# A change to a kernel

A Trainium2 kernel in raw Bass. Each change is traced through the code before it is run; then its result is given, and at the end why.

## The inputs

From the reference program:

~~~python
D_MODEL = 1024
BATCH = 1
SEQ = 512
DEPTH = 2
HEAD_DIM = 64
GROUP_HEADS = 4
GROUP_WIDTH = GROUP_HEADS * HEAD_DIM
N_MIXERS = 4
MIX_WIDTH = N_MIXERS * GROUP_WIDTH
DIFF_HALF = HEAD_DIM // 2
MLSTM_CHUNK = 64
MLSTM_CONV = 4
HGRN_KEY = 64
HGRN_CHUNK = 16
NSA_KV_DIM = HEAD_DIM
CMP_LEN = 32
CMP_STRIDE = 16
SEL_BLOCK = 64
SEL_TOPK = 16
WINDOW = 512
Q_BLOCK = 128
N_GROUPS = 4
EXPERTS_PER_GROUP = 8
TOPK_IN_GROUP = 2
D_EXPERT = 256
EPS = 1e-6
NEG_INF = -1e30
LB_FLOOR = 1e-30
F32 = jnp.float32
IN_WIDTHS = (
    GROUP_WIDTH, GROUP_WIDTH, GROUP_WIDTH,
    GROUP_WIDTH, GROUP_WIDTH, GROUP_WIDTH, GROUP_HEADS, GROUP_HEADS, GROUP_WIDTH,
    GROUP_HEADS * HGRN_KEY, GROUP_HEADS * HGRN_KEY, GROUP_WIDTH, GROUP_WIDTH,
    GROUP_WIDTH, 6 * NSA_KV_DIM, 3 * GROUP_HEADS,
)
IN_COLS = sum(IN_WIDTHS)
kernel_name = "hymba_style_diffattn_mlstm_hgrn2_nsa_hmoe"
~~~

The reference program's inputs, by name, type and shape:

~~~text
x: float32 [1, 512, 1024]
norm_mix: float32 [2, 1024]
norm_ffn: float32 [2, 1024]
w_in: float32 [2, 1024, 3476]
w_out: float32 [2, 1024, 1024]
diff_q_gain: float32 [2, 32]
diff_k_gain: float32 [2, 32]
diff_lambda: float32 [2, 4, 32]
diff_sub_gain: float32 [2, 4, 64]
mlstm_conv: float32 [2, 4, 512]
mlstm_gate_bias: float32 [2, 2, 4]
mlstm_out_gain: float32 [2, 4, 64]
hgrn_lower_bounds: float32 [2, 256]
hgrn_out_gain: float32 [2, 4, 64]
nsa_cmp_pos: float32 [2, 2, 32, 64]
nsa_cmp_w1: float32 [2, 2, 2048, 64]
nsa_cmp_w2: float32 [2, 2, 64, 64]
nsa_q_gain: float32 [2, 64]
nsa_k_gain: float32 [2, 3, 64]
nsa_out_gain: float32 [2, 4, 64]
moe_w_group: float32 [2, 1024, 4]
moe_b_group: float32 [2, 4]
moe_w_expert: float32 [2, 1024, 32]
moe_b_expert: float32 [2, 32]
moe_w_gate: float32 [2, 4, 8, 1024, 256]
moe_w_up: float32 [2, 4, 8, 1024, 256]
moe_w_down: float32 [2, 4, 8, 256, 1024]
~~~

## The kernel

This version passes the check below. Parts that the changes do not touch are left out, as marked.

~~~python
import math
from contextlib import ExitStack
import numpy as np
import concourse.bass as bass
from concourse import mybir
F32 = mybir.dt.float32
I32 = mybir.dt.int32
ALU = mybir.AluOpType
ACT = mybir.ActivationFunctionType
AX = mybir.AxisListType
LAYERS, SEQ, DIM = 2, 512, 1024
P = 128
NC = SEQ // P
# ... lines 14 to 18 left out
EPS = 1e-6
NEG = -1e30
CMP_LEN, CMP_STRIDE = 32, 16
NCMP = (SEQ - CMP_LEN) // CMP_STRIDE + 1
# ... lines 23 to 49 left out
C_NM, C_NF, C_CONV, C_POS, C_LB, C_GB, C_QK, C_OG, CW = 0, 8, 16, 32, 64, 68, 70, 75, 83
K_ID, K_LVL, K_CAUS, K_CMPB, K_CMPV, K_SEG, K_IOTA = (
    0, 128, 896, 1024, 1520, 1644, 2156)
K_SLOT, K_BLK, K_THR, K_UP, K_FOLD, K_TOK, K_BASE, K_HALF, K_OOB, K_MASK, K_WAIT, KW_ALL = (
# ... lines 54 to 63 left out
ITERS, COL, UNITS, OUT_OF = [], [], [], []
# ... lines 65 to 77 left out
UNIT_OF = {i: n for n, u in enumerate(UNITS) for i in u}
LAST = [k not in OUT_OF[n + 1:] for n, k in enumerate(OUT_OF)]
# ... lines 80 to 88 left out
TABW = BLOCKS + 4
OUTSIDE = 8192
SECOND = 1024
# ... lines 92 to 98 stand in the diff
    out = []
    for k in range(len(UNITS) + 6):
# ... lines 101 to 115 left out
def psum_plan():
# ... lines 117 to 126 left out
    for l in range(LAYERS):
# ... lines 128 to 132 left out
        for g, parts in enumerate(PROJ):
# ... lines 134 to 187 left out
class Steps:
    def __init__(self, eng, own):
        self.eng, self.own, self.n = eng, own, {}
    def count(self, ins, sem):
        ins.then_inc(sem, 1)
        self.n[id(sem)] = self.n.get(id(sem), 0) + 1
        return self.n[id(sem)]
    def then(self, ins, sem=None):
        sem = self.own if sem is None else sem
        self.eng.wait_ge(sem, self.count(ins, sem))
def build(nc, d, out):
    ctx = ExitStack()
    with ctx:
# ... lines 201 to 204 left out
        X = sb("X", [P, NC, DIM])
        K = sb("K", [P, KW_ALL])
        R = sb("R", [P, RW])
        C = sb("C", [P, CW])
# ... lines 209 to 218 left out
        tok = area(0, [NC, DIM])
# ... lines 220 to 222 left out
        bias = area(29776, [8, 512])
# ... lines 224 to 252 left out
        U = M[:, 2048:4096].rearrange("p (a v i) -> p a v i", a=2, v=HD)
# ... lines 254 to 261 left out
        wdn = [area(a, [2, DIM]) for a in (4096, 10240, 29776, 13392, 35920, 37968, 15440)]
        h2n = area(23632, [2, DIM])
        h2T = area(21584, [KD, 2 * P])
        gi = area(12288, [TABW]).bitcast(I32)
        si = area(12340, [TABW]).bitcast(I32)
# ... lines 267 to 286 left out
        yc = area(25680, [NC, 2 * DIM])
        ident = K[:, K_ID:K_ID + P]
        caus = K[:, K_CAUS:K_CAUS + P]
        index = sb("index", [P, 2, 2], I32)
# ... lines 291 to 293 left out
        def small(*shape):
            n = int(np.prod(shape))
            v = st[:, at_st[0]:at_st[0] + n]
            at_st[0] += n
            if len(shape) == 2:
                v = v.rearrange("p (a b) -> p a b", a=shape[0])
            if len(shape) == 3:
                v = v.rearrange("p (a b c) -> p a b c", a=shape[0], b=shape[1])
            return v
        Hd, posb, Kc, KcT, Vc = small(NCMP), small(2), small(2, HD), small(2, CW32), small(HEADS, HD)
        nmax, psumcol, fac = small(len(ITERS)), small(len(ITERS)), small(len(ITERS))
        ms, rs = small(152), small(152)
        mgain = small(5)
        lam4, lam = small(2), small(1)
        cmx, cfac = small(16), small(16)
        gcol = small(2, NC, HEADS)
        mden = small(NC)
# ... lines 311 to 316 stand in the diff
        rx = (rx0, rx1)
        group_logits = Hv.rearrange("p c (g e) -> p c g e", g=GROUPS)
        rank, blk, quot = (small(2 * NC) for _ in range(3))
        ebf = small(TABW)
        which = small(2 * NC)
        wait = small(TABW)[0:1, :].bitcast(I32)
        oblk8 = small(2 * NC, EXPERTS)
        tmp = oblk8[:, 0:HEADS, :].rearrange("p a b -> p (a b)")
# ... lines 325 to 331 stand in the diff
        full = [sem(f"bank_full{i}") for i in range(8)]
# ... lines 333 to 337 left out
        moe = [{n: sem(f"{n}_{l}") for n in """tr_full tr_copied gu_full silu_done act_ready turned_full actT_ready
            y_full y_copied gather0 gather1 scatter0 scatter1 gather_index scatter_index""".split()
                + [f"{n}{i}" for n in ("gu_in", "dn_in") for i in range(RING)]}
               for l in range(LAYERS)]
        h_rows = nc.dram_tensor("h_rows", (2 * SEQ, 512), F32, kind="Internal").ap()
        m_rows = nc.dram_tensor("m_rows", (HEADS, SEQ), F32, kind="Internal").ap()
        x_rows = nc.dram_tensor("x_rows", (SEQ, DIM), F32, kind="Internal").ap()
# ... lines 345 to 350 left out
        def filled(ins, key):
            ins.then_inc(full[at[key][0]], 1)
# ... lines 353 to 356 left out
        def release(ins, key):
            ins.then_inc(free[at[key][0]], 1)
# ... lines 359 to 361 left out
        def x_ready(eng, l, c=NC - 1):
            if l:
                eng.wait_ge(s["x_new"], NC * (l - 1) + c + 1)
            else:
                eng.wait_ge(x_in[c], 16)
        def out_done(eng, l, u):
            if LAST[u]:
                ready(eng, (l,) + OUT_OF[u])
            else:
                eng.wait_ge(s["o_done"], INNER[-1] * l + INNER[u])
        def y_columns(v, m):
            a = (104, 120, 80, 136)[m]
            return v[:, a:a + 16].rearrange("p (c h) -> p c h", c=NC)
        def pairs(eng, l):
            eng.wait_ge(s["count_ready"], l + 1)
            return eng.value_load(ebt[0:1, BLOCKS:BLOCKS + 1], min_val=1, max_val=(BLOCKS - PEEL) // 2)
        def gathered(e, u):
            return 16 * (e // 2 + 1) if isinstance(e, int) else e * 8 + (16 - 8 * u)
        def slot(e, u):
            return e % RING if isinstance(e, int) else PEEL % RING + u
# ... lines 382 to 408 left out
        def _(sp):
            for c in range(NC):
                sp.dma_start(X[:, c, :], d["x"][P * c:P * (c + 1), :]).then_inc(x_in[c], 16)
# ... lines 412 to 456 left out
            def park(l):
                for c in range(NC):
                    for j in range(2):
                        copied(sp, (l, "wo", c, j))
                    sp.dma_start(x_rows[P * c:P * (c + 1), :], X[:, c, :]).then_inc(s["x_out"], 16)
# ... lines 462 to 473 left out
            def load_experts(l):
# ... lines 475 to 481 left out
                with sp.Fori(0, more) as turn:
                    for u in range(2):
                        e = turn * 2 + (PEEL + u)
                        x = bass.ds(sp.value_load(ebt[0:1, bass.ds(e, 1)], min_val=0, max_val=EXPERTS - 1), 1)
                        emptied = sp.value_load(wait[0:1, bass.ds(e, 1)], min_val=PEEL - RING + 1, max_val=BLOCKS)
                        gate_up(l, e, u, x, emptied)
                        down(l, e, u, x, emptied)
                sp.wait_ge(m["y_full"], PEEL - 4)
                if l + 1 < LAYERS:
                    load_in(l + 1, 0)
                sp.wait_ge(m["gu_full"], PEEL)
                sp.dma_start(X[:, :, :], x_rows.rearrange("(c p) n -> p c n", p=P)).then_inc(s["x_back"], 16)
                sp.wait_ge(m["tr_copied"], more * 2 + (PEEL + 1))
                if l + 1 < LAYERS:
                    load_parameters(l + 1)
                for u in range(2):
                    sp.wait_ge(m[f"scatter{u}"], more * 16 + 8 * PEEL)
# ... lines 499 to 537 left out
            for c in range(NC):
                x_ready(sp, LAYERS, c)
                sp.dma_start(out[P * c:P * (c + 1), :], X[:, c, :]).then_inc(s["out_done"], 16)
            sp.wait_ge(s["out_done"], 16 * NC)
        @block.tensor
        def _(pe):
# ... lines 544 to 551 left out
            def input_turned(l, c):
                pe.wait_ge(s["h_ready"], NC * l + c + 1)
# ... lines 554 to 600 left out
            def compress_keys(l):
                t = take(pe, (l, "ck"))
                pe.wait_ge(s["ck_n"], l + 1)
# ... lines 604 to 613 left out
            def attend(l):
                prob = scratch(l)
                for kind, i in attention_order():
                    if kind == "cp":
                        pe.wait_ge(s["cs_p"], l + 1)
# ... lines 619 to 628 left out
                    elif kind == "T":
                        u = UNITS[i]
                        if len(u) == 2:
                            pe.wait_ge(s["mixed"], MIXED[-1] * l + MIXED[i])
                        else:
                            pe.wait_ge(s["exp_done"], len(ITERS) * l + u[0] + 1)
                        for j in range(ITERS[u[0]][1] + 1):
                            last = pe.transpose(t[:, j * P:(j + 1) * P], prob[:, u[0] % RUN, j * P:(j + 1) * P], ident)
                    elif kind == "O":
# ... lines 638 to 648 left out
                        else:
                            last.then_inc(s["o_done"], 1)
# ... lines 651 to 787 left out
            def experts(l):
# ... lines 789 to 799 left out
                def down(e, u, n):
                    static = isinstance(e, int)
# ... lines 802 to 813 left out
                def step(e, u, n):
                    static = isinstance(e, int)
# ... lines 816 to 844 left out
                pe.wait_ge(m["gather1"], more * 16 + (8 * PEEL + 16))
            pe.wait_ge(s["const_in"], 16)
            for l in range(LAYERS):
# ... lines 848 to 899 left out
                pe.wait_ge(s["qkn_ready"], l + 1)
# ... lines 901 to 946 left out
        def _(pool):
            last_h_row, last_y_row = pool.to_reg(2 * SEQ - 1), pool.to_reg(4 * SEQ - 1)
            for l in range(LAYERS):
# ... lines 950 to 956 left out
                def column(table, i, e, u, sig, n):
                    pool.tensor_copy(index[:, i, u:u + 1], table[:, bass.ds(e, 1)]).then_inc(m[sig], 1)
                    done = pool.to_reg(n)
                    pool.wait_ge(s["route_ready"], l + 1)
                    pool.wait_ge(m[sig], done)
                    return index[:, i, u:u + 1]
                def gather(e, u):
                    static = isinstance(e, int)
                    pool.wait_ge(s["route_ready"], l + 1)
                    if not static or e >= 2:
                        pool.wait_ge(m["tr_full"], e - 1)
                    at_row = gi[:, e:e + 1] if static else column(gi, 0, e, u, "gather_index", e - (PEEL + 1))
                    pool.indirect_dma_start(
                        out=hg[:, u, :], out_offset=None, in_=h_rows,
                        in_offset=bass.IndirectOffsetOnAxis(ap=at_row, axis=0),
                        bounds_check=last_h_row, oob_is_err=False).then_inc(m[f"gather{u}"], 16)
# ... lines 973 to 980 stand in the diff
                        bounds_check=last_y_row, oob_is_err=False).then_inc(m[f"scatter{u}"], 16)
# ... lines 982 to 988 left out
                for u in range(2):
                    scatter(more * 2 + (PEEL - 2 + u), u)
# ... lines 991 to 999 stand in the diff
            def input_copied(l, c):
                t = ready(act, (l, "ht", c, 0))
                for k in range(4):
                    ins = act.activation(hT[:, k, c * P:(c + 1) * P], t[:, k * P:(k + 1) * P], ACT.Copy,
                                         scale=C[:, C_NM + k:C_NM + k + 1])
                release(ins, (l, "ht", c, 0))
            def rows_norm(l, c):
                for j in range(2):
# ... lines 1008 to 1020 stand in the diff
                    .then_inc(s["h2_ready"], 1)
            def root(l, u, a):
                act.wait_ge(s["mean"], ROOTS * l + u + 1)
                act.activation(a, a, ACT.Sqrt).then_inc(s["root"], 1)
            def evens(l, name, col, tiles=range(0, KD, 2)):
                for k in tiles:
                    t = ready(act, (l, name, k))
                    release(act.activation(hT[:, k, :], t[:, :], ACT.Copy, scale=C[:, col + k:col + k + 1]),
                            (l, name, k))
            def qk_tiles(l, k):
                t = ready(act, (l, "qk", k))
                for where, gain in QK_COPIES[k]:
                    ins = act.activation(qk_tile(where), t[:, :], ACT.Copy, scale=gain_column(gain))
                release(ins, (l, "qk", k))
            def copies(l, g, first, end):
                for kind, a, n, what, c in TILES[g][first:end]:
                    key = ptile(l, g, kind, what, c)
                    t = ready(act, key)
                    if kind == "n":
                        ins = act.activation(Pn[:, c, what:what + n], t[:, 0:n], ACT.Copy)
                    elif what[0] == "m":
                        ins = act.activation(mraw[:, int(what[1]), 3:], t[:, :], ACT.Copy)
                    else:
                        ins = act.activation(hqf[:, int(what[1]), :], t[:, :], ACT.Copy)
                    release(ins, key)
            def gates(l, a, n):
                act.activation(Pn[:, :, a:a + n], Pn[:, :, a:a + n], ACT.Sigmoid).then_inc(s["gsig"], 1)
            def experts(l):
# ... lines 1049 to 1055 left out
                def step(e, u, _):
                    static = isinstance(e, int)
                    act.wait_ge(m["gu_full"], e + 1)
                    if not static or e >= 2:
                        act.wait_ge(m["act_ready"], e - 1)
                    act.activation(sil[:, u, :], psum[2 + u][0:SLOTS, 0:FF], ACT.Silu).then_inc(m["silu_done"], 1)
                    if e >= 1 if static else u:
                        outputs(e - 1, 1 - u)
                    if e == PEEL - 1 if static else u:
# ... lines 1065 to 1076 stand in the diff
                    if c:
                        input_copied(l, c - 1)
# ... lines 1079 to 1088 left out
                act.activation(kk[:, :, :], hqf[:, 2:4, :], ACT.Sigmoid, scale=-1.0).then_inc(s["hsig"], 1)
                for j in range(2):
                    t = ready(act, (l, "ch", j))
                    r = slice(HD * j, HD * (j + 1))
                    sc.then(act.activation(posb[r, j:j + 1], t[r, NCMP:NCMP + 1], ACT.Copy))
                    o, hidden = Hd[r, :], t[r, 0:NCMP]
                    if j:
                        o = Hv[r, :, 0:NCMP]
                        hidden = hidden.rearrange("p (o n) -> p o n", o=1).to_broadcast([HD, HEADS, NCMP])
                    release(act.activation(o, hidden, ACT.Gelu_apprx_tanh, bias=posb[r, j:j + 1]), (l, "ch", j))
# ... lines 1099 to 1105 left out
                act.activation(hq, hq, ACT.Silu).then_inc(s["hsig"], 1)
                def level(lev):
# ... lines 1108 to 1114 stand in the diff
                level(3)
                copies(l, G_CI, 2, 3)
# ... lines 1117 to 1131 left out
                for j in range(P // HB):
                    t = ready(act, (l, "hu", j))[:, :].rearrange("p (a c v) -> p a v c", a=2, c=NC)
                    if j < P // HB - 1:
                        ins = act.activation(U[:, :, :, j + 1::4], t, ACT.Copy)
                    else:
                        ins = act.activation(U[:, :, :, 4::4], t[:, :, :, 0:NC - 1], ACT.Copy)
                    release(ins, (l, "hu", j))
# ... lines 1139 to 1153 left out
                sc.then(act.activation(gMt[:, :], gMt[:, :], ACT.Exp))
                act.activation(gMt[:, :], gMt[:, :], ACT.Ln, bias=1.0).then_inc(s["gate_b"], 1)
                copies(l, G_AQ, 1, 4)
                copied(act, (l, "gc"))
                act.activation(gcol[:, 1], gcol[:, 1], ACT.Exp, scale=-1.0).then_inc(s["en_d"], 1)
                def head(h):
                    for c in range(NC):
# ... lines 1161 to 1163 left out
                        if i >= 2:
                            act.wait_ge(s["w_ready"], NC * HEADS * l + i - 1)
# ... lines 1166 to 1184 stand in the diff
                        n = (ITERS[i][1] + 1) * P
                        copied(act, (l, "S", i))
# ... lines 1187 to 1189 left out
                        act.activation(prob[:, i % RUN, 0:n], negS[:, i % RUN, 0:n], ACT.Exp, scale=-1.0,
                                       bias=nmax[:, a:a + 1], accum_out=psumcol[:, a:a + 1]).then_inc(s["exp_done"], 1)
                    if k == 4:
                        act.wait_ge(s["cs_x"], l + 1)
                        act.activation(Sc, Sc, ACT.Exp).then_inc(s["cs_e"], 1)
                    if k >= 3:
                        u = k - 3
                        n = (ITERS[UNITS[u][0]][1] + 1) * P
                        t = ready(act, (l, "T", u))
# ... lines 1199 to 1208 stand in the diff
                for i in range(2):
                    act.wait_ge(s["rt_x"], 2 * l + i + 1)
                    a = rx[i]
# ... lines 1212 to 1214 left out
        def _(dve):
            sv = Steps(dve, s["dve_own"])
            then = sv.then
# ... lines 1218 to 1229 stand in the diff
                release(mul(hT[:, 4:8, c * P:(c + 1) * P], t[:, :].rearrange("p (k n) -> p k n", k=4),
                            C[:, C_NM + 4:C_NM + 8].rearrange("p (k o) -> p k o", o=1).to_broadcast([P, 4, P])),
                        (l, "ht", c, 1))
            def rows_norm(l, c):
                t = ready(dve, (l, "h2", c, 1))
                if c >= 2:
                    dve.wait_ge(s["routed"], 2 * l + c - 1)
# ... lines 1237 to 1245 stand in the diff
                    t = ready(dve, (l, name, k))
                    release(dve.tensor_scalar(hT[:, k, :], t[:, :], C[:, col + k:col + k + 1], None, ALU.mult),
                            (l, name, k))
            def qk_tiles(l, k):
                t = ready(dve, (l, "qk", k))
                for where, gain in QK_COPIES[k]:
                    ins = dve.tensor_scalar(qk_tile(where), t[:, :], gain_column(gain), None, ALU.mult)
                release(ins, (l, "qk", k))
            def masked_gains(l):
                dve.tensor_scalar(mgain[:, 0:4], K[:, K_MASK:K_MASK + 4], C[:, C_QK:C_QK + 1], HALF ** -0.5,
                                  ALU.mult, ALU.mult)
                then(dve.tensor_scalar(mgain[:, 4:5], C[:, C_QK + 2:C_QK + 3], HD ** -0.5, None, ALU.mult))
            def position_sums(l):
# ... lines 1259 to 1261 left out
                dve.tensor_reduce(posw[:, :, :], posx.rearrange("p j i m -> p j m i"), AX.X, ALU.add) \
                    .then_inc(s["pos_sum"], 1)
            def compress_inputs(l):
                key = (l, "pt", "kv")
                dve.memset(Hv[:, :, NCMP:], 0.0)
                t = ready(dve, key)
                for j in range(2):
                    src = t[HD * j:HD * (j + 1), :]
                    dve.tensor_copy(kcT[0:HD, j, :], src)
                    ins = dve.tensor_copy(kcT[HD:P, j, 0:SEQ - 1], src[:, 1:])
                release(ins, key)
            def mul(o, a, c):
                return dve.tensor_tensor(o, a, c, ALU.mult)
            def squares_of(parts):
                for a, n, o in parts:
                    last = mul(tok[:, :, o:o + n], Pn[:, :, a:a + n], Pn[:, :, a:a + n])
                then(last)
            def sums_of(parts):
                for o, n, w, a in parts:
                    g = n // w
                    last = dve.tensor_reduce(ms[:, a:a + NC * g].rearrange("p (c g) -> p c g", c=NC),
                                             tok[:, :, o:o + n].rearrange("p c (g w) -> p c g w", w=w),
                                             AX.X, ALU.add)
                then(last)
            def query_squares(l):
                projected(dve, l, (G_DQ, G_AQ))
                squares_of(((AQ, 512, 0), (DQ, GW, 512)))
                sums_of(((0, 512, HALF, 0), (512, GW, HD, 64)))
# ... lines 1290 to 1296 stand in the diff
                    mul(tok[:, :, o:o + n].rearrange("p c (g w) -> p c g w", w=w),
                        Pn[:, :, a:a + n].rearrange("p c (g w) -> p c g w", w=w),
                        rs[:, r:r + NC * g].rearrange("p (c g o) -> p c g o", c=NC, o=1).to_broadcast([P, NC, g, w]))
            def key_squares(l):
                projected(dve, l, (G_KS,))
                squares_of(((KS, HD, 768), (KW, HD, 896)))
                sums_of(((768, HD, HD, 96), (896, HD, HD, 100)))
# ... lines 1304 to 1310 stand in the diff
                        last = mul(tok[:, :, o + HD * i:o + HD * (i + 1)], Pn[:, :, a:a + HD],
                                   rs[:, r:r + NC].rearrange("p (c o) -> p c o", o=1).to_broadcast([P, NC, HD]))
                last.then_inc(s["qkn_ready"], 1)
            def differential_lambda_exponents(l):
                v = R[:, R_LAM:R_LAM + 4 * HALF].rearrange("p (a b w) -> p a b w", a=2, b=2)
                then(mul(tmp[:, 0:2 * HALF].rearrange("p (a w) -> p a w", a=2), v[:, :, 0, :], v[:, :, 1, :]))
                dve.tensor_reduce(lam4, tmp[:, 0:2 * HALF].rearrange("p (a w) -> p a w", a=2), AX.X, ALU.add) \
# ... lines 1318 to 1322 left out
            def compress_squares(l):
                t = ready(dve, (l, "cc", 0))
                release(dve.tensor_copy(Kc[0:NCMP, 0, :], t[0:NCMP, 0:HD]), (l, "cc", 0))
# ... lines 1326 to 1330 left out
                then(mul(tmp[0:NCMP, 0:HD], Kc[0:NCMP, 0, :], Kc[0:NCMP, 0, :]))
                then(dve.tensor_reduce(ms[0:NCMP, 0:1], tmp[0:NCMP, 0:HD], AX.X, ALU.add))
# ... lines 1333 to 1339 stand in the diff
                last.then_inc(s["ck_n"], 1)
            def compress_keys(l):
                t = ready(dve, (l, "ck"))
                for o in range(2):
                    ins = dve.tensor_scalar(KcT[:, o, 0:NCMP], t[:, 0:NCMP], K[:, K_MASK + 4 + o:K_MASK + 5 + o], None,
                                            ALU.mult)
                release(ins, (l, "ck"))
            def compressed_scores(l):
                bc = K[:, K_CMPB:K_CMPB + 16 * NCMP].rearrange("p (a n) -> p a n", n=NCMP)
                dve.memset(ScP[:, :, NCMP:], 0.0)
                t = ready(dve, (l, "cs", 0))
                release(dve.tensor_tensor(Sc, t[:, :].rearrange("p (a n) -> p a n", n=CW32)[:, :, 0:NCMP], bc, ALU.add),
                        (l, "cs", 0))
                copied(dve, (l, "cs", 0))
                then(dve.tensor_reduce(cmx[:, :], Sc, AX.X, ALU.max))
                dve.tensor_tensor(Sc, Sc,
                                  cmx.rearrange("p (a o) -> p a o", o=1).to_broadcast([P, 16, NCMP]),
                                  ALU.subtract).then_inc(s["cs_x"], 1)
            def compressed_probabilities(l):
                dve.wait_ge(s["cs_e"], l + 1)
                dve.wait_ge(s["gsig"], 3 * (l + 1))
                then(dve.tensor_reduce(cfac[:, :], Sc, AX.X, ALU.add))
# ... lines 1362 to 1365 left out
                V4 = K[:, K_CMPV:K_CMPV + NC * NCMP].rearrange("p (c o n) -> p c o n", c=NC, o=1)
                then(mul(S4, S4, V4.to_broadcast([P, NC, HEADS, NCMP])))
                mul(Sc, Sc, cfac.rearrange("p (a o) -> p a o", o=1).to_broadcast([P, 16, NCMP])) \
                    .then_inc(s["cs_p"], 1)
# ... lines 1370 to 1377 left out
            def attend(l):
                dve.wait_ge(s["bias_in"], 16 * (l + 1))
                prob = scratch(l)
                def negated(i):
# ... lines 1382 to 1384 left out
                    if i >= RUN:
                        dve.wait_ge(s["exp_done"], len(ITERS) * l + i - RUN + 1)
                    release(dve.tensor_tensor_reduce(
                        out=negS[:, i % RUN, 0:n], in0=t[:, 0:n], in1=bias[:, MAPS[m][4], SEQ - n:SEQ],
                        scale=-1.0, scalar=3e38, op0=ALU.add, op1=ALU.min, accum_out=nmax[:, COL[i]:COL[i] + 1]),
                        (l, "S", i))
                def mix(i):
                    n = (ITERS[i][1] + 1) * P
                    dve.wait_ge(s["exp_done"], len(ITERS) * l + i + 2)
# ... lines 1394 to 1396 left out
                    then(dve.scalar_tensor_tensor(f, f, lam, psumcol[:, a:a + 1], ALU.mult, ALU.mult))
                    dve.scalar_tensor_tensor(prob[:, i % RUN, 0:n], prob[:, (i + 1) % RUN, 0:n], f, prob[:, i % RUN, 0:n],
                                             ALU.mult, ALU.add).then_inc(s["mixed"], 1)
# ... lines 1400 to 1427 left out
                for k in range(len(UNITS) + 6):
# ... lines 1429 to 1434 left out
                    if k == 7:
# ... lines 1436 to 1442 stand in the diff
                        compressed_outputs(l)
# ... lines 1444 to 1453 left out
            def convolve(l):
                projected(dve, l, (G_M,))
                for j in range(4):
                    for i in range(4):
                        w = C[:, C_CONV + 4 * i + j:C_CONV + 4 * i + j + 1]
                        src = mraw[:, i, j:j + SEQ]
                        if j == 0:
                            last = dve.tensor_scalar(mqk[:, i, :], src, w, None, ALU.mult)
                        else:
                            last = dve.scalar_tensor_tensor(mqk[:, i, :], src, w, mqk[:, i, :], ALU.mult, ALU.add)
# ... lines 1464 to 1466 left out
            def gate_rows(l):
# ... lines 1468 to 1474 left out
                dve.scalar_tensor_tensor(gMt[:, :], gM[:, :], -1.0, gM[:, :], ALU.mult, ALU.min).then_inc(s["gate_a"], 1)
                dve.wait_ge(s["gate_b"], l + 1)
                then(dve.scalar_tensor_tensor(gM[:, :], gM[:, :], 0.0, gMt[:, :], ALU.min, ALU.subtract))
                then(dve.tensor_tensor_scan(gMt[:, :], K[0:HEADS, K_IOTA + PER_GROUP - 1:K_IOTA + PER_GROUP].to_broadcast([HEADS, SEQ]), gM[:, :], 0.0,
                                            ALU.mult, ALU.add))
# ... lines 1480 to 1551 left out
            def hgrn_gates(l):
# ... lines 1553 to 1562 left out
                dve.tensor_scalar(Xe[:, :, :], Xe[:, :, :], LN_SPLIT, 1.0, ALU.mult, ALU.min).then_inc(s["hF"], 1)
                dve.wait_ge(s["hF"], l + 1)
            def hgrn_levels(l):
# ... lines 1566 to 1615 left out
                for hp in range(2):
                    last = dve.tensor_tensor_scan(M[:, 1024 * hp:1024 * (hp + 1)],
                                                  M[:, 25680 + 1024 * hp:25680 + 1024 * (hp + 1)],
                                                  M[:, 2048 + 1024 * hp:2048 + 1024 * (hp + 1)],
                                                  0.0, ALU.mult, ALU.add)
                last.then_inc(s["hst"], 1)
            def y_squares(l, m, first=0, heads=HEADS):
# ... lines 1623 to 1625 left out
                then(dve.tensor_reduce(y_columns(ms, m)[:, :, first:first + heads],
                                       q.rearrange("p c (h w) -> p c h w", w=HD), AX.X, ALU.add))
            def y_mean(m, first=0, heads=HEADS):
                v = y_columns(ms, m)[:, :, first:first + heads]
                dve.tensor_scalar(v, v, 1.0 / HD, EPS, ALU.mult, ALU.add).then_inc(s["mean"], 1)
            def y_scaled(m, first=0, heads=HEADS):
                y = Y[m][:, :, HD * first:HD * (first + heads)].rearrange("p c (h w) -> p c h w", w=HD)
# ... lines 1633 to 1639 stand in the diff
                                       ALU.mult))
                y_scaled(0)
                y_scaled(3, 0, 2).then_inc(s["y_ready"], 1)
            def hgrn_gated(l):
# ... lines 1644 to 1650 stand in the diff
                t = ready(dve, (l, "rt"))
                dve.wait_ge(s["rows_scale"], NC * (l + 1))
# ... lines 1653 to 1660 left out
                def first_best(v, n, best, hot):
                    then(dve.tensor_reduce(best, v, AX.X, ALU.max))
                    then(dve.tensor_tensor(hot, v, col(best, n), ALU.is_equal))
                    then(mul(hot, hot, desc[:, :, PER_GROUP - n:].to_broadcast([P, NC, n])))
                    then(dve.tensor_reduce(rmark, hot, AX.X, ALU.max))
                    then(dve.tensor_tensor(hot, hot, col(rmark, n), ALU.is_equal))
                first_best(rt[:, :, 0:GROUPS], GROUPS, rbest, ghot)
                dve.tensor_tensor(rx[0], rt[:, :, 0:GROUPS], col(rbest, GROUPS), ALU.subtract).then_inc(s["rt_x"], 1)
                gh4 = ghot.rearrange("p c (g o) -> p c g o", o=1).to_broadcast([P, NC, GROUPS, PER_GROUP])
                then(mul(group_logits[:, :, :, :], rt[:, :, GROUPS:].rearrange("p c (g e) -> p c g e", g=GROUPS), gh4))
                then(dve.tensor_reduce(l8, group_logits[:, :, :, :].rearrange("p c g e -> p c e g"), AX.X, ALU.add))
                first_best(l8, PER_GROUP, rbest, hot1)
                then(dve.scalar_tensor_tensor(l8, hot1, -3e38, l8, ALU.mult, ALU.add))
                first_best(l8, PER_GROUP, rsecond, hot2)
                dve.tensor_tensor(rx[1], rsecond, rbest, ALU.subtract).then_inc(s["rt_x"], 1)
                for i, hot in enumerate((hot1, hot2)):
# ... lines 1677 to 1684 left out
                then(dve.tensor_reduce(which, oblk8, AX.X, ALU.add))
                dve.wait_ge(s["rt_e"], 2 * (l + 1))
                dve.tensor_reduce(gprob, rx[0], AX.X, ALU.add)
                then(dve.tensor_scalar(rbest, rx[1], 1.0, None, ALU.add))
                dve.reciprocal(gprob, gprob)
                then(dve.reciprocal(rbest, rbest))
                then(mul(gprob, gprob, rbest))
                then(mul(rx[1], rx[1], gprob))
# ... lines 1693 to 1733 left out
                then(dve.tensor_reduce(ebf[0:1, EXPERTS:BLOCKS], eb, AX.X, ALU.add))
# ... lines 1735 to 1738 left out
                then(dve.tensor_reduce(ebf[0:1, BLOCKS:BLOCKS + 1], rtmp[0:1, 0:more // 2 - 1], AX.X, ALU.add))
# ... lines 1740 to 1745 left out
                dve.tensor_scalar(absent, v, 0.5, K[:, K_OOB:K_OOB + 1], ALU.is_lt, ALU.mult)
                then(dve.tensor_scalar(second, v, float(SECOND) + 0.5, None, ALU.is_gt))
                release(dve.scalar_tensor_tensor(row, second, -float(SECOND), v, ALU.mult, ALU.add), (l, "rb"))
                copied(dve, (l, "rb"))
                dve.tensor_scalar(second, second, 2.0, K[:, K_HALF:K_HALF + 1], ALU.mult, ALU.subtract)
                then(dve.tensor_scalar(row, row, 2.0, K[:, K_BASE:K_BASE + 1], ALU.mult, ALU.add))
                dve.tensor_tensor(tab[:, 3, :], row, absent, ALU.add)
                then(dve.scalar_tensor_tensor(second, row, 2.0, second, ALU.mult, ALU.add))
                then(dve.tensor_tensor(second, second, absent, ALU.add))
                dve.tensor_copy(gi, tab[:, 3, :])
                dve.tensor_copy(si, second).then_inc(s["route_ready"], 1)
            def experts(l):
# ... lines 1758 to 1761 left out
                def tokens(e, u):
                    static = isinstance(e, int)
                    dve.wait_ge(m["tr_full"], e + 1)
                    if not static or e >= 2:
# ... lines 1766 to 1769 left out
                def step(e, u, _):
# ... lines 1771 to 1776 left out
                    if not isinstance(e, int) or e >= 2:
                        dve.wait_ge(m["y_full"], e - 1)
# ... lines 1779 to 1807 stand in the diff
                differential_lambda_exponents(l)
                lower_bound_exponents(l)
# ... lines 1810 to 1843 left out
                def add_out(c, j):
                    t = ready(dve, (l, "wo", c, j))
                    x = X[:, c, 512 * j:512 * j + 512]
# ... lines 1847 to 1857 left out
                rows_norm(l, NC - 1)
# ... lines 1859 to 1865 stand in the diff
    p = np.arange(P)
# ... lines 1867 to 1878 left out
    dist = tokens - (CMP_STRIDE * np.arange(NCMP) + CMP_LEN - 1)[None, None, :]
# ... lines 1880 to 1882 left out
    k[:, K_CMPB:K_CMPB + 16 * NCMP] = cb.reshape(P, -1)
    k[:, K_CMPV:K_CMPV + NC * NCMP] = v.reshape(P, -1)
# ... lines 1885 to 1897 left out
    k[:, K_WAIT:K_WAIT + TABW] = np.where(turn < PEEL + 2, np.maximum(turn - RING + 1, 0), turn - 1)
# ... lines 1899 to 1903 left out
def _layout(v):
    rows = np.concatenate([v[n].reshape(LAYERS, -1) for n in (
        "nsa_k_gain", "moe_b_group", "moe_b_expert", "diff_lambda")], 1)
    cols = np.zeros((LAYERS, P, CW), np.float32)
    for l in range(LAYERS):
# ... lines 1909 to 1912 left out
        cols[l, :, C_LB:C_LB + 4] = v["hgrn_lower_bounds"].reshape(LAYERS, 2, P).transpose(2, 0, 1).reshape(P, 4)
        cols[l, 0:HEADS, C_GB:C_GB + 2] = v["mlstm_gate_bias"][l].T
        for i, gain in enumerate((v["diff_q_gain"][l], v["diff_k_gain"][l], v["nsa_q_gain"][l], v["nsa_k_gain"][l][1],
# ... lines 1916 to 1938 left out
~~~

## The check

Each version is built for the chip and then run in the instruction-level simulator with its race detector on. The run must end, and the outputs must be finite and agree with the reference within bounds. A version can fail by a data race, a semaphore race, a deadlock, NaN or inf, wrong values, a read of memory that it has not written, or a refusal by the build. The simulator fills memory that was never written with NaN and refuses most reads of bytes that still belong to an earlier tile.

## Change 1, to the kernel above

~~~diff
--- before.py
+++ after.py
@@ -92,7 +92,7 @@
 PEEL = 32
 RING = 7
 WOFF = [0, 512, 896, 1152]
-ROOTS = 15
+ROOTS = 7
 def halves(l):
     return (1, 0) if (l * LOADS + len(W_IN)) % 2 else (0, 1)
 def attention_order():
@@ -311,6 +311,7 @@
         lbx, lbs, lbc = small(2, 2), small(2, 2), small(4, 2)
         dec = small(2, NB)
         nopcell, Hv = small(1), small(HEADS, CW32)
+        small_eps, rooted = small(1), small(1)
         rbest, rsecond, rmark, gprob, rx1 = (small(NC) for _ in range(5))
         ghot, rx0 = small(NC, GROUPS), small(NC, GROUPS)
         hot1, hot2, l8 = (small(NC, PER_GROUP) for _ in range(3))
@@ -325,7 +326,7 @@
         posw = oblk8[:, HEADS:2 * HEADS, :].rearrange("p (j a) b -> p j (a b)", j=2)
         assert at_st[0] <= ST
         names = """h_scale routed count_ready pos_sum m_out m_in x_out x_back wr_ready hg_zero rows_scale h2_ready sel_ready ob_ready route_ready x_new const_in par_in w1_in bias_in wr_in out_done
-            act_own dve_own ss mean root h_ready qkn_ready ck_n cs_x cs_e cs_p mixed gsig exp_done o_done
+            act_own dve_own in_root row_root eps_set mean root h_ready qkn_ready ck_n cs_x cs_e cs_p mixed gsig exp_done o_done
             lam_d lam_e conv_m silu_m gate_a gate_b gate_r en_d vm_ready md me w_ready
             lb_a lb_b hsig hF hln hx he hqk hst hq_in u_zero y_ready rt_x rt_e""".split()
         s = {n: sem(n) for n in names}
@@ -973,8 +974,8 @@
                 def scatter(e, u):
                     static = isinstance(e, int)
                     pool.wait_ge(s["route_ready"], l + 1)
+                    at_row = si[:, e:e + 1] if static else column(si, 1, e, u, "scatter_index", e - (PEEL - 3))
                     pool.wait_ge(m["y_copied"], e + 1)
-                    at_row = si[:, e:e + 1] if static else column(si, 1, e, u, "scatter_index", e - (PEEL - 3))
                     pool.indirect_dma_start(
                         out=y_rows, out_offset=bass.IndirectOffsetOnAxis(ap=at_row, axis=0),
                         in_=ysb[:, u, :], in_offset=None,
@@ -991,9 +992,12 @@
         @block.scalar
         def _(act):
             sc = Steps(act, s["act_own"])
+            def mean_root(a, sig):
+                act.activation(a, a, ACT.Sqrt, scale=1.0 / DIM, bias=small_eps).then_inc(s[sig], 1)
             def square(l, c):
                 x_ready(act, l, c)
-                act.activation(tok[:, c, :], X[:, c, :], ACT.Square, accum_out=ms[:, c:c + 1]).then_inc(s["ss"], 1)
+                sc.then(act.activation(tok[:, c, :], X[:, c, :], ACT.Square, accum_out=ms[:, c:c + 1]))
+                mean_root(ms[:, c:c + 1], "in_root")
             def scaled(l, c):
                 act.wait_ge(s["h_scale"], NC * l + c + 1)
                 act.activation(tok[:, c, :], X[:, c, :], ACT.Copy, scale=rs[:, c:c + 1]).then_inc(s["h_ready"], 1)
@@ -1008,13 +1012,13 @@
                     copied(act, (l, "wo", c, j))
                 if c >= 2:
                     act.wait_ge(h2_out[c - 2], 16 * (l + 1))
-                act.activation(h2n[:, c % 2, :], X[:, c, :], ACT.Square, accum_out=ms[:, c:c + 1]).then_inc(s["ss"], 1)
+                sc.then(act.activation(h2n[:, c % 2, :], X[:, c, :], ACT.Square, accum_out=ms[:, c:c + 1]))
                 t = ready(act, (l, "h2", c, 0))
                 if c >= 2:
                     act.wait_ge(s["routed"], 2 * l + c - 1)
                 release(act.activation(h2T[:, 0:4, c % 2 * P:(c % 2 + 1) * P], t[:, :].rearrange("p (k n) -> p k n", k=4),
                                        ACT.Copy), (l, "h2", c, 0))
-                root(l, 11 + c, ms[:, c:c + 1])
+                mean_root(ms[:, c:c + 1], "row_root")
                 act.wait_ge(s["rows_scale"], NC * l + c + 1)
                 act.activation(h2n[:, c % 2, :].rearrange("p (k q) -> p k q", k=KD),
                                X[:, c, :].rearrange("p (q k) -> p k q", k=KD), ACT.Copy, scale=rs[:, c:c + 1]) \
@@ -1065,12 +1069,11 @@
                         outputs(e, u)
                 blocks(act, more, step)
             act.wait_ge(s["const_in"], 16)
+            act.wait_ge(s["eps_set"], 1)
             for l in range(LAYERS):
-                square(l, 0)
+                act.activation(rooted, small_eps, ACT.Sqrt)
                 for c in range(NC):
-                    root(l, c, ms[:, c:c + 1])
-                    if c + 1 < NC:
-                        square(l, c + 1)
+                    square(l, c)
                     scaled(l, c)
                     if c == 1:
                         act.wait_ge(s["par_in"], 32 * (l + 1))
@@ -1108,7 +1111,7 @@
                     act.wait_ge(s["hx"], (LEVELS + 1) * l + lev)
                     act.activation(Xe[:, :, :], Xe[:, :, :], ACT.Exp).then_inc(s["he"], 1)
                 level(1)
-                root(l, 4, ms[0:NCMP, 0:1])
+                root(l, 0, ms[0:NCMP, 0:1])
                 copies(l, G_CI, 0, 1)
                 level(2)
                 copies(l, G_CI, 1, 2)
@@ -1166,19 +1169,19 @@
                         act.activation(E[:, c % 2, 0:n], D[:, c % 2, 0:n], ACT.Exp, scale=-1.0).then_inc(s["me"], 1)
                 head(0)
                 copies(l, G_KS, 0, 2)
-                root(l, 5, ms[:, 0:96])
+                root(l, 1, ms[:, 0:96])
                 head(1)
                 copies(l, G_KS, 2, 4)
                 head(2)
                 copies(l, G_AV, 0, 2)
-                root(l, 6, ms[:, 96:104])
+                root(l, 2, ms[:, 96:104])
                 head(3)
                 copies(l, G_AV, 2, 4)
                 projected(act, l, (G_KS,))
                 gates(l, DG, 12)
                 for k in range(0, KD, 2):
                     qk_tiles(l, k)
-                root(l, 7, ms[:, 120:136])
+                root(l, 3, ms[:, 120:136])
                 prob = scratch(l)
                 for k in range(len(UNITS) + 3):
                     for i in UNITS[k] if k < len(UNITS) else ():
@@ -1199,10 +1202,10 @@
                         if u >= 4:
                             out_done(act, l, u - 4)
                         release(act.activation(probT[:, u % 4, 0:n], t[:, 0:n], ACT.Copy), (l, "T", u))
-                root(l, 8, y_columns(ms, 3)[:, :, 0:2])
-                root(l, 9, ms[:, 104:120])
+                root(l, 4, y_columns(ms, 3)[:, :, 0:2])
+                root(l, 5, ms[:, 104:120])
                 evens(l, "yt", C_OG, (4, 5, 2, 3, 0, 1))
-                root(l, 10, y_columns(ms, 3)[:, :, 2:4])
+                root(l, 6, y_columns(ms, 3)[:, :, 2:4])
                 evens(l, "yt", C_OG, (6,))
                 for c in range(NC):
                     rows_norm(l, c)
@@ -1218,12 +1221,8 @@
             def inv_root(l, u, a):
                 dve.wait_ge(s["root"], ROOTS * l + u + 1)
                 then(dve.reciprocal(rs[:a.shape[0], 0:a.shape[1]], a))
-            def input_mean(l, c):
-                dve.wait_ge(s["ss"], 2 * NC * l + c + 1)
-                dve.tensor_scalar(ms[:, c:c + 1], ms[:, c:c + 1], 1.0 / DIM, EPS, ALU.mult, ALU.add) \
-                    .then_inc(s["mean"], 1)
             def input_scale(l, c):
-                dve.wait_ge(s["root"], ROOTS * l + c + 1)
+                dve.wait_ge(s["in_root"], NC * l + c + 1)
                 dve.reciprocal(rs[:, c:c + 1], ms[:, c:c + 1]).then_inc(s["h_scale"], 1)
             def input_copied(l, c):
                 t = ready(dve, (l, "ht", c, 1))
@@ -1237,9 +1236,7 @@
                 release(dve.tensor_copy(h2T[:, 4:8, c % 2 * P:(c % 2 + 1) * P], t[:, :].rearrange("p (k n) -> p k n", k=4)),
                         (l, "h2", c, 1))
                 a = ms[:, c:c + 1]
-                dve.wait_ge(s["ss"], NC * (2 * l + 1) + c + 1)
-                dve.tensor_scalar(a, a, 1.0 / DIM, EPS, ALU.mult, ALU.add).then_inc(s["mean"], 1)
-                dve.wait_ge(s["root"], ROOTS * l + 12 + c)
+                dve.wait_ge(s["row_root"], NC * l + c + 1)
                 dve.reciprocal(rs[:, c:c + 1], a).then_inc(s["rows_scale"], 1)
             def odds(l, name, col, tiles=range(1, KD, 2)):
                 for k in tiles:
@@ -1290,7 +1287,7 @@
                 dve.tensor_scalar(ms[:, 0:64], ms[:, 0:64], 1.0 / HALF, EPS, ALU.mult, ALU.add)
                 dve.tensor_scalar(ms[:, 64:96], ms[:, 64:96], 1.0 / HD, EPS, ALU.mult, ALU.add).then_inc(s["mean"], 1)
             def query_scale(l):
-                dve.wait_ge(s["root"], ROOTS * l + 6)
+                dve.wait_ge(s["root"], ROOTS * l + 2)
                 then(dve.reciprocal(rs[:, 0:96], ms[:, 0:96]))
                 for a, n, w, o, r in ((AQ, 512, HALF, 0, 0), (DQ, GW, HD, 512, 64)):
                     g = n // w
@@ -1304,7 +1301,7 @@
                 dve.tensor_scalar(ms[:, 96:104], ms[:, 96:104], 1.0 / HD, EPS, ALU.mult, ALU.add) \
                     .then_inc(s["mean"], 1)
             def key_scale(l):
-                dve.wait_ge(s["root"], ROOTS * l + 7)
+                dve.wait_ge(s["root"], ROOTS * l + 3)
                 then(dve.reciprocal(rs[:, 96:104], ms[:, 96:104]))
                 for a, o, r in ((KS, 768, 96), (KW, 896, 100)):
                     for i in range(2):
@@ -1333,7 +1330,7 @@
                 dve.tensor_scalar(ms[0:NCMP, 0:1], ms[0:NCMP, 0:1], 1.0 / HD, EPS, ALU.mult, ALU.add) \
                     .then_inc(s["mean"], 1)
             def compress_norm(l):
-                inv_root(l, 4, ms[0:NCMP, 0:1])
+                inv_root(l, 0, ms[0:NCMP, 0:1])
                 for i in (1, 0):
                     last = dve.scalar_tensor_tensor(Kc[0:NCMP, i, :], Kc[0:NCMP, 0, :], rs[0:NCMP, 0:1],
                                                     R[0:NCMP, R_NK:R_NK + HD], ALU.mult, ALU.mult)
@@ -1436,7 +1433,7 @@
                         compressed_probabilities(l)
                     if k == 10:
                         compressed_turned(l)
-                        dve.wait_ge(s["root"], ROOTS * l + 8)
+                        dve.wait_ge(s["root"], ROOTS * l + 4)
                         then(dve.reciprocal(rs[:, 120:136], ms[:, 120:136]))
                         y_scaled(1).then_inc(s["y_ready"], 1)
                     if k == 13:
@@ -1633,7 +1630,7 @@
                 f = y_columns(rs, m)[:, :, first:first + heads]
                 return mul(y, y, f.rearrange("p c (h o) -> p c h o", o=1).to_broadcast([P, NC, heads, HD]))
             def first_outputs_scaled(l):
-                dve.wait_ge(s["root"], ROOTS * l + 10)
+                dve.wait_ge(s["root"], ROOTS * l + 6)
                 dve.reciprocal(y_columns(rs, 3)[:, :, 0:2], y_columns(ms, 3)[:, :, 0:2])
                 then(dve.reciprocal(rs[:, 104:120], ms[:, 104:120]))
                 then(dve.tensor_scalar(rs[:, 104:120], rs[:, 104:120], 1.0 - (0.8 - 0.6 * math.exp(-0.3 * l)), None,
@@ -1644,7 +1641,7 @@
                 dve.wait_ge(s["gsig"], 3 * l + 2)
                 then(mul(Y[2], Y[2], Pn[:, :, CG:CG + GW]))
             def output_norms(l):
-                dve.wait_ge(s["root"], ROOTS * l + 11)
+                dve.wait_ge(s["root"], ROOTS * l + 7)
                 then(dve.reciprocal(y_columns(rs, 3)[:, :, 2:4], y_columns(ms, 3)[:, :, 2:4]))
                 y_scaled(3, 2, 2).then_inc(s["y_ready"], 1)
             def route(l):
@@ -1779,29 +1776,31 @@
                     dve.tensor_copy(actT[:, u, :], psum[4 + u][:, 0:P]).then_inc(m["actT_ready"], 1)
                 tokens(0, 0)
                 blocks(dve, more, step)
-            def combine(l, c):
+            def combine_first(l, c):
                 dve.wait_ge(s["x_back"], 16 * (l + 1))
                 dve.wait_ge(yc_in[c], 16 * (l + 1))
-                for j, w in enumerate((gprob, rx[1])):
-                    ins = dve.scalar_tensor_tensor(X[:, c, :], yc[:, c, DIM * j:DIM * (j + 1)], w[:, c:c + 1],
-                                                   X[:, c, :], ALU.mult, ALU.add)
-                    if j == 0:
-                        then(ins)
-                ins.then_inc(s["x_new"], 1)
+                then(dve.scalar_tensor_tensor(X[:, c, :], yc[:, c, 0:DIM], gprob[:, c:c + 1],
+                                              X[:, c, :], ALU.mult, ALU.add))
+            def combine_second(l, c):
+                dve.scalar_tensor_tensor(X[:, c, :], yc[:, c, DIM:2 * DIM], rx[1][:, c:c + 1],
+                                         X[:, c, :], ALU.mult, ALU.add).then_inc(s["x_new"], 1)
+            dve.memset(small_eps, EPS).then_inc(s["eps_set"], 1)
             then(dve.memset(KcT[:, :, NCMP:], 0.0))
             dve.wait_ge(s["const_in"], 16)
             for l in range(LAYERS):
                 if l:
-                    combine(l - 1, 0)
+                    combine_first(l - 1, 0)
+                    combine_second(l - 1, 0)
                 for c in range(NC):
                     if l and c + 1 < NC:
-                        combine(l - 1, c + 1)
-                    input_mean(l, c)
+                        combine_first(l - 1, c + 1)
+                    input_scale(l, c)
+                    if l and c + 1 < NC:
+                        combine_second(l - 1, c + 1)
                     if c == 1:
                         dve.wait_ge(s["par_in"], 32 * (l + 1))
                     if c:
                         input_copied(l, c - 1)
-                    input_scale(l, c)
                 input_copied(l, NC - 1)
                 dve.memset(mraw[:, :, 0:3], 0.0)
                 masked_gains(l)
@@ -1859,7 +1858,8 @@
                 route(l)
                 experts(l)
             for c in range(NC):
-                combine(LAYERS - 1, c)
+                combine_first(LAYERS - 1, c)
+                combine_second(LAYERS - 1, c)
 _NAMED = ["x", "w_in", "w_out", "nsa_cmp_w1", "nsa_cmp_w2", "moe_w_group", "moe_w_expert",
           "moe_w_gate", "moe_w_up", "moe_w_down"]
 def _constants():
~~~

### Trace

1. Hunks in order.
- `ROOTS` 15 → 7: the per-layer stride of `mean` and `root`.
- New `small_eps`, `rooted`: two [128,1] fp32 cells of `st`; later `small` offsets move by 2.
- Semaphore `ss` removed; `in_root`, `row_root`, `eps_set` added.
- Pool `scatter`: `column(si, ...)`, which writes `index[:, 1, u]`, moves ahead of the `y_copied` wait.
- Act `mean_root`, `square`: Sqrt on `ms[:, c]` with scale 1/DIM and bias `small_eps`; Square now goes through `sc.then`.
- Act `rows_norm`: the same, signalling `row_root`.
- Act main: wait on `eps_set`, a Sqrt into `rooted` per layer, `square(c)` then `scaled(c)`.
- Act `root` indices 4..10 → 0..6.
- DVE: `input_mean` removed; `input_scale` waits on `in_root`; `rows_norm` loses its `ss` wait and mean, and waits on `row_root`.
- DVE `root` waits 6, 7, 5, 8, 10, 11 → 2, 3, 1, 4, 6, 7.
- `combine` split in two; memset of `small_eps`; loop reordered; final loop calls both halves.

2. Do the `mean`/`root` counts agree? The old 15 were 4 input, 7 middle and 4 row roots. The DVE drops 8 `mean` increments per layer and act drops 8 `root` calls, which leaves 7. Act `root(l,u)` waits `mean ≥ 7l+u+1`: 1..7 in layer 0, 8..14 in layer 1. The DVE waits map as follows: `inv_root(l,0)` → 1 (u=0), `query_scale` 2 (u=1, `ms[:,0:96]`), `key_scale` 3 (u=2), k==10 4 (u=3, `120:136`), `first_outputs_scaled` 6 (u=4 and 5), `output_norms` 7 (u=6). Every wait names the root of the columns it reads. Each semaphore has one incrementing engine. The printed part shows no remaining `s["ss"]`; left-out lines cannot be checked.

3. `small_eps` and `rooted`. `dve.memset(small_eps, EPS).then_inc(s["eps_set"], 1)` writes the cell once, and `act.wait_ge(s["eps_set"], 1)` precedes every read. The Trainium skill, "ScalarE: Activation LUTs", gives func(scale·in + bias) with an immediate scale and a per-partition pointer bias, so sqrt(sum/1024 + EPS) matches the old value. `rooted` is never read. It is written twice by act, with many `sc.then` waits between the two writes. `ST` is left out, so `assert at_st[0] <= ST` cannot be summed; the growth is 8 bytes.

4. Input loop, layer 0. Act runs Square(0), waits on `act_own`, runs Sqrt (`in_root`=1), then waits `h_scale ≥ 1`. DVE `input_scale(0,0)` waits `in_root ≥ 1` and its reciprocal raises `h_scale` to 1. `scaled` rewrites `tok[:,0]` after the Square's own wait. At c=1 act reaches `h_ready`=2, waits on `par_in`, then runs `input_copied(0)`. The DVE does `input_scale(1)`, waits on `par_in`, then `input_copied(0)`. c=3 ends at `in_root`=4 and `h_scale`=4. Act `square(2)` follows `input_copied(0)`, which needs PE's `h_ready ≥ 1`, already met. The chain has no cycle.

5. Layer 1. The DVE combines chunk 0 (`x_new`=1). At c=0 it runs `combine_first(1)`, then `input_scale(1,0)` waiting `in_root ≥ 5`. Act `square(1,0)` needs `x_new ≥ 1`, which is met. `combine_second(1)` gives `x_new`=2. At c=2, `in_root ≥ 7` needs `x_new ≥ 3`, issued at c=1, and act's `input_copied(0)`, which needs PE only. c=3 needs `x_new`=4 from c=2. The two halves on `X[:,c]` are ordered by `then(...)` in `combine_first`. The final loop brings `x_new` to 8, which the store waits for. Act's write of `ms[:,c]` in layer 1 follows `rows_scale ≥ c+1`, the DVE's last printed read of that cell.

6. `rows_norm`. Act runs Square, waits on `act_own`, copies into `h2T`, runs Sqrt (`row_root`=4l+c+1), then waits `rows_scale`. The DVE does `ready` on the "h2" key, copies, then waits `row_root ≥ 4l+c+1`. Act needs nothing from that DVE step before its Sqrt. The old DVE `ss` wait is replaced by the stronger `row_root` wait. The rewrite of `h2n` is ordered through `act_own`, which closes this step.

7. The moved `column`. `index[:, 1, u]` is written by `pool.tensor_copy` and read by the indirect scatter DMA as its offsets. Static blocks use `si` directly. The first dynamic calls are e=30 and 31, with `scatter_index` targets 30−29=1 and 2. The tail's `more*2+30+u` equals 32 and 33 for `more`=1, with targets 3 and 4. So scatter(30) reads `index[:,1,0]` and scatter(32) overwrites it. This pair occurs on every run because `more ≥ 1`.

8. Is that overwrite ordered after the read of scatter(30)? The DMA's completion signal is `scatter0`. Pool never waits on it in the printed lines. Before the change, the copy stood behind `y_copied ≥ 33`. That count comes from act's `outputs(32, 0)`, which refills `ysb[:,0,:]`, the source of scatter(30), so it has to follow `scatter0`. The body of `outputs` is left out. After the change, the copy for e=32 has behind it, besides `column`'s waits for its own copies, `route_ready`, `y_copied ≥ 32` from scatter(31), and the gathers' `tr_full` waits. `y_copied ≥ 32` concerns `ysb[:,1,:]` and scatter(29), not scatter(30).

9. Could another wait close it? `gather(e)` waits `tr_full ≥ e−1`, which tracks PE transposes and protects `hg` and `index[:,0,u]`. It would reach `scatter0`, for one, if PE had waited on `y_copied ≥ 33`. That count is not needed until down(34) refills the bank, later than scatter(32). The loop body, lines 982–988, is left out. Queue order does not help either. The Trainium skill, "DMA: Bandwidth & Descriptors", makes the completion semaphore the ordering a kernel has over a DMA, and it does not state that the offsets are consumed before the next Pool instruction. The write to `index[:,1,0]` is therefore unordered against the read of scatter(30), and likewise u=1 for 33 against 31.

10. Other neighbours. The semaphore count rises by 2 in net; the total is not printed. The `scatter_index` counts are unchanged, and `column` still waits for its own copy before the DMA. The gather path is untouched.

11. Weighing. Steps 2 to 6 close on printed lines, with no deadlock, wrong value or unwritten read. One fault stays open: in layer 0's expert phase the `tensor_copy` into `index[:, 1, u]` for block 32 has lost the only printed wait that tied it to the completion of scatter(30). The missing order is structural, so the race detector should report it on any schedule. The remaining doubt lies in the left-out loop body and in how the offset read is timed. The forecast is a data race.

Verdict before the run: it fails with a data race (chance of passing: 33 in 100).

### Result

The version failed with a data race.

~~~text
RaceCondition: Single-core race (core 0)
WRITE(index) without proper synchronization with prior op READ(index) that updates scatter0_0 to 256, but this WRITE only waited on scatter0_0 >= 240.
Prior Instruction I-6987 :  PL DMACopy wait:S[y_copied_0]>=R[Pool_tmp_6984] out=[dt.float32@y_rows_set:[[512, 2048], [1, 512]]] in=[dt.float32@area_set+24656:[[44112, 128], [1, 512]], dt.int32@index_set+2:[[4, 128], [1, 1]], R[Pool_val_2047_6742]] queue=qPoolDynamic mode=Copy oob_is_err=False cce_op=AluOpType.bypass single_packet=False ant_dge_precooked=False  update:S[scatter0_0]+=16
Current Instruction I-7021 :  PL TensorCopy out=[dt.int32@index_set+2:[[4, 128], [1, 1]]] in=[dt.int32@area_set:R[Pool_tmp_7028][[44112, 128], [1, 1]]]  update:S[scatter_index_0]++1
~~~

## Trying a fix

Steps 7 to 9 found this. `index_set+2` is `index[:, 1, 0]`; the DMACopy raising `scatter0_0` to 256 is scatter(30), and the TensorCopy for block 32 is ordered only after 240, scatter(28). The moved `column` line must return behind the `y_copied` wait.

~~~diff
--- before.py
+++ after.py
@@ -975,6 +975,6 @@
                     static = isinstance(e, int)
                     pool.wait_ge(s["route_ready"], l + 1)
+                    pool.wait_ge(m["y_copied"], e + 1)
                     at_row = si[:, e:e + 1] if static else column(si, 1, e, u, "scatter_index", e - (PEEL - 3))
-                    pool.wait_ge(m["y_copied"], e + 1)
                     pool.indirect_dma_start(
                         out=y_rows, out_offset=bass.IndirectOffsetOnAxis(ap=at_row, axis=0),
~~~

The copy for block e again follows `y_copied` at e + 1, which likely follows the completion of the scatter two blocks earlier, because that scatter reads the same half of `ysb`. Both u = 0 and u = 1 are covered, and no count or allocation changes. The remaining risk is a second fault in the new root handshakes or the split `combine`, especially in layer 1, which the first message could have hidden. Steps 2 to 6 hold, so a pass is likely. Chance of passing: 90 in 100.

The patched version passed the check.

The run confirms that restoring the `y_copied` wait ahead of `column` removes the race and that no further fault shows in the simulator; the patched version was not run on a chip. The patch cures the fault. It gives up one part of the change, the offset copy ahead of `y_copied`, and keeps the rest. The body of `outputs` is left out, but only the place of the `y_copied` wait differs between the two versions, so the pass shows that in the simulator this wait carries the earlier scatter's completion.

## Why change 1 failed

A write to `index` must follow the completion count of the indirect DMA that last read the cell as its offsets; the rule comes from the message. Before the change, `y_copied` ≥ 33 stood ahead of block 32's copy and carried that completion, as the pass of the patched version shows. The route is likely a wait in `outputs`, whose body is left out.

Harm on a chip is unclear (not run). The Trainium skill, "DMA: Bandwidth & Descriptors", says that GpSimd generates an indirect DMA's descriptors.

The trace in hindsight. The forecast was right. Steps 7 and 8 decided it, naming scatter(30) and the copy for block 32.

Step 8 understates one chain: "`y_copied ≥ 32` concerns `ysb[:,1,:]` and scatter(29)". That count also covers the output of block 30, which likely had to wait for scatter(28) before refilling `ysb[:, 0, :]`, hence 15·16 = 240. The step's conclusion, that the count does not reach scatter(30), holds.

Steps 7 to 9 rested on left-out lines: the loop body and `outputs`. Step 3 rested on the unprinted `ST`. The message settles both doubts of step 11 for the simulator: the loop body adds no closing wait, and the offset read counts until `scatter0_0` is updated. The patched version differs from the failing one only in the order of two scatter lines, and its pass bears out steps 2 to 6 there.

To carry over. When the write of a reused offset cell is moved above a wait, check whether that wait was what tied the write, through another engine, to the completion semaphore of the indirect DMA that last read the cell. Count the value reached with and without the wait.
